# A change to a kernel

A Trainium2 kernel in Tile for eight cores. Each change is traced through the code before it is run; then its result is given, and at the end why.

## The inputs

From the reference program:

~~~python
D_MODEL = 1024
BATCH = 1
SEQ = 1024
DEPTH = 1
N_BRANCHES = 4
MIX_W = D_MODEL // 4
N_GROUPS = 4
GROUP_W = MIX_W // N_GROUPS
POOL_WINDOWS = (2, 4, 8, 16)
SHORT_CONV_K = 3
CONFORMER_CONV_K = 31
CHUNK = 128
COL_POOL = 0
COL_SCONV = MIX_W
COL_CONF = 4 * MIX_W
COL_GMLP = 6 * MIX_W
COL_GATE = 8 * MIX_W
IN_COLS = COL_GATE + N_BRANCHES * D_MODEL
MEM_LEN = 256
N_XA_HEADS = 4
XA_HEAD_DIM = D_MODEL // N_XA_HEADS
N_EXPERTS = 16
N_EXPERT_GROUPS = 4
EXPERTS_PER_GROUP = N_EXPERTS // N_EXPERT_GROUPS
GROUP_SCORE_TOPK = 2
TOP_K = 2
D_EXPERT = D_MODEL // 4
ALPHA = (2 * DEPTH) ** 0.25
BETA = (8 * DEPTH) ** -0.25
LN_EPS = 1e-5
kernel_name = 'hybrid_gated_pool_conv_gmlp_xattn_grouped_moe'
~~~

The reference program's inputs, by name, type and shape, before any split over the cores:

~~~text
x: bfloat16 [1, 1024, 1024]
mem: bfloat16 [1, 256, 1024]
w_in: bfloat16 [1, 1024, 6144]
b_gate: bfloat16 [1, 4096]
pool_w: bfloat16 [1, 4, 64, 64]
pool_scale: bfloat16 [1, 256]
sc_conv_w: bfloat16 [1, 3, 256]
cf_conv_w: bfloat16 [1, 31, 256]
cf_ln_g: bfloat16 [1, 256]
cf_ln_b: bfloat16 [1, 256]
gm_ln_g: bfloat16 [1, 256]
gm_ln_b: bfloat16 [1, 256]
gm_ws: bfloat16 [1, 4, 128, 128]
gm_bs: bfloat16 [1, 4, 128]
w_branch: bfloat16 [1, 4, 256, 1024]
w_out: bfloat16 [1, 1024, 1024]
ln1_g: bfloat16 [1, 1024]
ln1_b: bfloat16 [1, 1024]
xa_wq: bfloat16 [1, 1024, 1024]
xa_wkv: bfloat16 [1, 1024, 2048]
xa_wo: bfloat16 [1, 1024, 1024]
ln2_g: bfloat16 [1, 1024]
ln2_b: bfloat16 [1, 1024]
router_w: bfloat16 [1024, 16]
router_b: bfloat16 [16]
moe_w_gu: bfloat16 [1, 16, 1024, 512]
moe_w_down: bfloat16 [1, 16, 256, 1024]
ln3_g: bfloat16 [1, 1024]
ln3_b: bfloat16 [1, 1024]
~~~

## The kernel

This version passes the check below.

~~~python
import numpy as np
from contextlib import ExitStack
import concourse.bass as bass
from concourse import mybir
from concourse.libnrt import PhysicalAddress, get_dma_mask_from_physical, logical_to_physical_core_id
from concourse.kernels.custom_comms.operand import DstId, remote_transfer
from concourse.replica_groups import get_hbm_peer
F32 = mybir.dt.float32
I32 = mybir.dt.int32
BF16 = mybir.dt.bfloat16
ACT = mybir.ActivationFunctionType
ALU = mybir.AluOpType
AX = mybir.AxisListType
POOL = mybir.EngineType.Pool
FB = [mybir.EngineType.PE, mybir.EngineType.DVE, mybir.EngineType.Activation, mybir.EngineType.SP]
NCORES = 8
TOK = 128
D = 1024
HALO = 32
TH = TOK + HALO
TP = TH + TOK
NE = 16
CAP = 48
EPS = 1e-5
ALPHA = 2.0 ** 0.25
A2 = 2.0 * ALPHA
GROUPS = [list(range(8))]
def input_shard_spec():
    return {}
def _tables():
    import ml_dtypes
    per = np.ones((8, 128, 35), np.float32)
    for h in range(2):
        for p in range(128):
            win = (2, 4, 8, 16)[h * 2 + p // 64]
            per[:, p, h * 17 + 16] = 1.0 / win
            for t in range(16):
                per[0, p, h * 17 + t] = win / min(t + 1, win)
    per[0, :, 34] = 0.0
    tri = np.zeros((128, 128), np.float32)
    for t in range(128):
        tri[:t, t] = 1.0
        tri[t, t] = -128.0
    iota = np.tile(np.arange(CAP, dtype=np.float32) - 128.0, (128, 1))
    low = np.tile((np.triu(np.ones((4, 4), np.float32)) * 2.0 ** -126).reshape(1, 16), (128, 1))
    ident = np.eye(128, dtype=np.float32)
    hi = np.float32(ml_dtypes.bfloat16(A2))
    lo = np.float32(A2) - hi
    cst = np.concatenate([ident, ident * hi, ident * lo, tri, iota, low], axis=1).astype(ml_dtypes.bfloat16)
    return per, cst
def _phys(lg, slot):
    return logical_to_physical_core_id(lg, slot, trn_type="TRN2")
def kernel(tc, ins, outs):
    nc = tc.nc
    out = outs[0]
    V = nc.vector
    per_np, cst_np = _tables()
    per_d = nc.inline_tensor(per_np, name="per_tab")
    cst_d = nc.inline_tensor(cst_np, name="cst_tab")
    x = ins["x"][0]
    w_in = ins["w_in"][0].rearrange("(k p) n -> p k n", p=128)
    def wview(ap):
        return ap.rearrange("(k p) n -> p k n", p=128)
    def after(dma, dep):
        tc.add_manual_dep(dma.ins, dep.ins.name,
                          mybir.DependencyInfo(mybir.DependencyClass.Sync, mybir.DependencyReason.DATA),
                          reason="load order")
    def pair_send(cc, sem, dst, src):
        for arm in tc.SwitchCoreId([POOL], n=128):
            peer = get_hbm_peer(arm.pa)
            cc.remote_dma_fused([remote_transfer(dst_ids=[DstId(rid=peer.peer_routing_id, pnc=peer.peer_pid)],
                                                 dma_engine_mask=peer.peer_dma_mask, remote_sem=sem.sem, src=src, dst=dst)])
        cc.wait_inc(sem, 16, acquire=[dst])
    pid = nc.sync.partition_id()
    half = nc.sync.snap(pid % 2)
    prow = nc.sync.snap((pid + 7) % 8)
    peer = nc.sync.snap((pid + 1 + (pid % 2) * 6) % 8)
    with (
        tc.sbuf_pool(name="const", bufs=1) as cp,
        tc.sbuf_pool(name="wts", bufs=1) as wp,
        tc.sbuf_pool(name="act", bufs=1) as ap,
        tc.sbuf_pool(name="small", bufs=3) as sp,
        tc.psum_pool(name="ps", bufs=4) as ps,
        tc.psum_pool(name="psb", bufs=4) as psb,
        ExitStack() as ctx,
    ):
        def pst(shape, dt=F32):
            return ps.tile(shape, dt, tag="ps", name="ps")
        def pe_warm(n):
            p_ = pst([128, 512])
            for _ in range(n):
                nc.tensor.matmul(p_[:], lhsT=ident, rhs=cst[:, 0:512], start=True, stop=True)
        def pbk(n=512):
            return psb.tile([128, n], F32, tag="pb", name="pb")
        early = ExitStack()
        ep = early.enter_context(tc.sbuf_pool(name="early", bufs=1))
        es = early.enter_context(tc.sbuf_pool(name="esm", bufs=2))
        xo = ap.tile([128, D], BF16, name="xo")
        xh = ep.tile([HALO, D], BF16, name="xh")
        xp = ep.tile([128, D], BF16, name="xp")
        per = cp.tile([128, 35], F32, name="per")
        cst = cp.tile([128, 528 + CAP], BF16, name="cst")
        vr1 = cp.tile([68, 128], BF16, name="vr1")
        bgr = cp.tile([16, 128], BF16, name="bgr")
        vr2 = cp.tile([10, 128], BF16, name="vr2")
        vr3 = cp.tile([32, 128], BF16, name="vr3")
        ident, idhi, idlo, tri, iota = (cst[:, 0:128], cst[:, 128:256], cst[:, 256:384], cst[:, 384:512],
                                        cst[:, 512:512 + CAP])
        low = cst[:, 512 + CAP:528 + CAP]
        ws_in = cp.tile([128, 4, 128], BF16, name="ws_in")
        pw_in = cp.tile([128, 2, 64], BF16, name="pw_in")
        gmrow = cp.tile([1, 512], BF16, name="gmrow")
        memt = ep.tile([128, 2, D], BF16, name="memt")
        wk = ep.tile([128, 8, 128], BF16, name="wk")
        wv = ep.tile([128, 8, 128], BF16, name="wv")
        kvw = wview(ins["xa_wkv"][0])
        wout = wp.tile([128, 8, D], BF16, name="wout", tag="wout")
        wq = wp.tile([128, 8, D], BF16, name="wq", tag="wq")
        kv = ap.tile([128, 8, 512], BF16, name="kv")
        brP = ap.tile([128, 4, 2, 128], BF16, name="brP")
        mgR = ap.tile([128, 4, 128], BF16, name="mgR")
        l1b = cp.tile([128, 2, D], BF16, name="l1b")
        wbr = ep.tile([128, 4, 2, 512], BF16, name="wbr")
        def v128(ap_):
            return ap_.rearrange("(r c) -> r c", c=128)
        def load_in(c0, parts=1):
            t = ep.tile([128, 8, 512], BF16, name="w%d" % c0, tag="w%d" % c0)
            n = 8 // parts
            for q in range(parts):
                nc.sync.dma_start(out=t[:, q * n:q * n + n, :], in_=w_in[:, q * n:q * n + n, c0:c0 + 512])
            return t
        def load_gate(b, dep=None):
            t = ep.tile([128, 8, 512], BF16, name="wg%d" % b, tag=("wg0", "wg1", "w1024", "w1536")[b])
            d = nc.sync.dma_start(out=t[:], in_=w_in[:, :, bass.ds(half * 512 + (2048 + b * 1024), 512)])
            if dep is not None:
                after(d, dep)
            return t
        vpos = {"cf": 0, "sc": 62, "bg": 68, "cf_ln_g": 0, "cf_ln_b": 2, "pool_scale": 4, "gm_bs": 6,
                "ln1_g": 10, "ln1_b": 18, "ln2_g": 26, "ln2_b": 34}
        def vcol(nm, i):
            return vc2[:, vpos[nm] + i:vpos[nm] + i + 1]
        def scw(i):
            return vc1[:, 62 + i:63 + i]
        def rstd_of(mv, eps):
            ve = sp.tile([128, 1], F32, tag="ve", name="ve")
            V.tensor_scalar(ve[:], mv[:, 1:2], eps, None, ALU.add)
            rs = sp.tile([128, 1], F32, tag="rs", name="rs")
            nc.gpsimd.tensor_tensor(rs[:], ve[:], mhalf[:], ALU.pow)
            return rs
        cca = ctx.enter_context(ExitStack())
        ordered = ctx.enter_context(ExitStack())
        ordered.enter_context(tc.manual_schedule(engines={mybir.EngineType.PE, mybir.EngineType.DVE,
                                                          mybir.EngineType.Activation, mybir.EngineType.SP}))
        nc.scalar.dma_start(out=cst[:], in_=cst_d[:, :])
        nc.scalar.dma_start(out=vr1[0:62, :], in_=ins["cf_conv_w"][0].rearrange("k (h c) -> (k h) c", c=128))
        nc.scalar.dma_start(out=vr1[62:68, :], in_=ins["sc_conv_w"][0].rearrange("k (h c) -> (k h) c", c=128))
        nc.sync.dma_start(out=xh[:], in_=x[bass.ds(prow * TOK + (TOK - HALO), HALO), :])
        nc.sync.dma_start(out=xo[:], in_=x[bass.ds(pid * TOK, TOK), :])
        nc.sync.dma_start(out=per[:], in_=per_d[bass.ds(pid, 1), :, :].rearrange("a p t -> (a p) t"))
        w_cf = load_in(1024, 2)
        nc.sync.dma_start(out=bgr[:],
                          in_=ins["b_gate"][0].rearrange("(b h r c) -> h b r c", b=4, h=2, c=128)[bass.ds(half, 1)]
                          .rearrange("a b r c -> (a b) r c"))
        w_gm = load_in(1536)
        w_s2 = load_in(512)
        w_s1 = load_in(0)
        nc.sync.dma_start(out=xp[:], in_=x[bass.ds(peer * TOK, TOK), :])
        wgt = [load_gate(0)]
        nc.sync.dma_start(out=memt[:], in_=ins["mem"][0].rearrange("(a p) d -> p a d", p=128))
        for nm, n in (("cf_ln_g", 2), ("cf_ln_b", 2), ("pool_scale", 2)):
            nc.gpsimd.dma_start(out=vr2[vpos[nm]:vpos[nm] + n, :], in_=v128(ins[nm][0]))
        nc.gpsimd.dma_start(out=vr2[6:10, :], in_=ins["gm_bs"][0])
        nc.gpsimd.dma_start(out=ws_in[:], in_=ins["gm_ws"][0].rearrange("g t s -> t g s"))
        nc.gpsimd.dma_start(out=pw_in[:], in_=ins["pool_w"][0].rearrange("(h q) c d -> (q c) h d", q=2))
        nc.gpsimd.dma_start(out=gmrow[:, 0:256], in_=ins["gm_ln_g"][:, :])
        nc.gpsimd.dma_start(out=gmrow[:, 256:512], in_=ins["gm_ln_b"][:, :])
        ones1 = cp.tile([1, 128], BF16, name="ones1")
        V.memset(ones1[:], 1.0)
        mhalf = cp.tile([128, 1], F32, name="mhalf")
        V.memset(mhalf[:], -0.5)
        bd = cp.tile([128, 2, 128], BF16, name="bd")
        V.memset(bd[:], 0.0)
        warm = cp.tile([1, 1], F32, name="warm")
        nc.scalar.activation(warm[:], mhalf[0:1, :], ACT.Gelu_apprx_tanh)
        vps = pst([128, 68], BF16)
        nc.tensor.transpose(vps[:], vr1[0:68, :], ident[:68, :68])
        cfb = cp.tile([128, 62], BF16, name="cfb")
        nc.scalar.copy(cfb[:], vps[:, 0:62])
        vc1 = cp.tile([128, 68], F32, name="vc1")
        V.tensor_copy(vc1[:], vps[:])
        xT = ap.tile([128, 8, TP], BF16, name="xT")
        V.tensor_scalar(xh[:], xh[:], per[:HALO, 34:35], None, ALU.mult)
        for k in range(0, 8, 4):
            p1 = pst([128, 4, TH], BF16)
            for j in range(4):
                nc.tensor.transpose(p1[:, j, HALO:TH], xo[:, bass.ts(k + j, 128)], ident)
            for j in range(4):
                nc.tensor.transpose(p1[:, j, 0:HALO], xh[:, bass.ts(k + j, 128)], ident[:HALO, :HALO])
            if k:
                nc.scalar.copy(xT[:, k:k + 4, 0:TH], p1[:])
            else:
                V.tensor_copy(xT[:, k:k + 4, 0:TH], p1[:])
        diag = ep.tile([128, 62, 128], BF16, name="diag")
        nc.gpsimd.tensor_tensor(diag[:, 36:62, :], ident.rearrange("p (o c) -> p o c", o=1).to_broadcast([128, 26, 128]),
                                cfb[:, 36:62].rearrange("p (k o) -> p k o", o=1).to_broadcast([128, 26, 128]), ALU.mult)
        for k in range(24):
            V.tensor_scalar(diag[:, k, :], ident, vc1[:, k:k + 1], None, ALU.mult)
        cc = cca.enter_context(tc.collective(replica_groups=GROUPS, shared_outs=[kv[:], brP[:], mgR[:]], sems=3))
        s_kv, s_br, s_mg = cc.sems
        last_mm = [None]
        def proj2(wt, c, n=TH):
            p_ = pst([128, 2, n])
            for h in range(2):
                for k in range(8):
                    last_mm[0] = nc.tensor.matmul(p_[:, h, :], lhsT=wt[:, k, c + h * 128:c + h * 128 + 128],
                                                  rhs=xT[:, k, TH - n:TH], start=k == 0, stop=k == 7)
            return p_
        pb = proj2(w_cf, 256)
        pa = proj2(w_cf, 0)
        th = ep.tile([128, 2, TH], F32, name="th")
        nc.scalar.activation(th[:], pb[:], ACT.Tanh, scale=0.5)
        z = ep.tile([128, 2, TH], BF16, name="z")
        V.scalar_tensor_tensor(z[:], th[:], 1.0, pa[:], ALU.add, ALU.mult)
        for k in range(24, 36):
            V.tensor_scalar(diag[:, k, :], ident, vc1[:, k:k + 1], None, ALU.mult)
        puv = pst([128, 512])
        for k in range(8):
            nc.tensor.matmul(puv[:], lhsT=xT[:, k, HALO:TH], rhs=w_gm[:, k, :], start=k == 0, stop=k == 7)
        uv = ep.tile([128, 512], F32, name="uv")
        nc.scalar.activation(uv[:], puv[:], ACT.Gelu_apprx_tanh)
        st2 = sp.tile([128, 6], F32, tag="st", name="st")
        mv2 = sp.tile([128, 2], F32, tag="mv", name="mv")
        V.bn_stats(st2[:], uv[:, 256:512])
        V.bn_aggr(mv2[:], st2[:])
        rs2 = rstd_of(mv2, EPS)
        pcv = pst([128, 256])
        for h in range(2):
            for k in range(31):
                nc.tensor.matmul(pcv[:, h * 128:(h + 1) * 128], lhsT=z[:, h, 2 + k:2 + k + 128],
                                 rhs=diag[:, k * 2 + h, :], start=k == 0, stop=k == 30)
        pcg = proj2(w_s2, 256)
        got_s2 = last_mm[0]
        after(nc.sync.dma_start(out=wk[:], in_=kvw[:, :, bass.ds(pid * 128, 128)]), got_s2)
        after(nc.sync.dma_start(out=wv[:], in_=kvw[:, :, bass.ds(pid * 128 + 1024, 128)]), got_s2)
        wgt.append(load_gate(1, got_s2))
        for nm in ("ln1_g", "ln1_b", "ln2_g", "ln2_b"):
            o = vpos[nm] - 10
            after(nc.sync.dma_start(out=vr3[o:o + 8, :], in_=v128(ins[nm][0])), got_s2)
        cg = ep.tile([128, 2, TH], F32, name="cg")
        nc.scalar.copy(cg[:], pcg[:])
        pgb = pst([128, 512])
        nc.tensor.matmul(pgb[:], lhsT=ones1[:], rhs=gmrow[:], start=True, stop=True)
        gmb = ep.tile([128, 512], F32, name="gmb")
        nc.scalar.copy(gmb[:], pgb[:])
        wsm = ep.tile([128, 4, 128], BF16, name="wsm")
        wsT = ep.tile([128, 4, 128], BF16, name="wsT")
        nc.gpsimd.affine_select(wsm[:], ws_in[:], pattern=[[0, 4], [-1, 128]], compare_op=ALU.is_ge, fill=0.0,
                                base=0, channel_multiplier=1)
        pw = pst([128, 4, 128], BF16)
        for g in range(4):
            nc.tensor.transpose(pw[:, g, :], wsm[:, g, :], ident)
        nc.scalar.copy(wsT[:], pw[:])
        vps2 = pst([128, 10], BF16)
        nc.tensor.transpose(vps2[:], vr2[:], ident[:10, :10])
        vc2 = cp.tile([128, 42], F32, name="vc2")
        V.tensor_copy(vc2[:, 0:10], vps2[:])
        halfv = cp.tile([128, 4], F32, name="halfv")
        V.tensor_scalar(halfv[:], vc2[:, 0:4], 0.5, None, ALU.mult)
        vps3 = pst([128, 16], BF16)
        nc.tensor.transpose(vps3[:], bgr[:], ident[:16, :16])
        hbg = cp.tile([128, 16], F32, name="hbg")
        V.tensor_scalar(hbg[:], vps3[:], 0.5, None, ALU.mult)
        vn = ep.tile([128, 256], F32, name="vn")
        vb = ep.tile([128, 256], BF16, name="vb")
        V.tensor_scalar(vn[:], uv[:, 256:512], mv2[:, 0:1], rs2[:], ALU.subtract, ALU.mult)
        nc.gpsimd.tensor_tensor(vn[:], vn[:], gmb[:, 0:256], ALU.mult)
        nc.gpsimd.tensor_tensor(vb[:], vn[:], gmb[:, 256:512], ALU.add)
        pp_ = pst([128, 8, 128], BF16)
        for k in range(8):
            nc.tensor.transpose(pp_[:, k, :], xp[:, bass.ts(k, 128)], ident)
        nc.scalar.copy(xT[:, :, TH:TP], pp_[:])
        brT = ep.tile([128, 4, 2, 128], BF16, name="brT")
        st = sp.tile([128, 6], F32, tag="st", name="st")
        mv = sp.tile([128, 2], F32, tag="mv", name="mv")
        V.bn_stats(st[:], pcv[:])
        V.bn_aggr(mv[:], st[:])
        rs = rstd_of(mv, 4.0 * EPS)
        cn = ep.tile([128, 256], BF16, name="cn")
        V.tensor_scalar(cn[:], pcv[:], mv[:, 0:1], rs[:], ALU.subtract, ALU.mult)
        pbg = proj2(w_s2, 0, 128)
        bg = ep.tile([128, 2, 128], F32, name="bg")
        nc.scalar.copy(bg[:], pbg[:])
        psv = pst([128, 256])
        for g in range(4):
            nc.tensor.matmul(psv[:, g * 64:(g + 1) * 64], lhsT=wsT[:, g, :], rhs=vb[:, g * 64:(g + 1) * 64],
                             start=True, stop=True)
        dt_ = ep.tile([128, 256], BF16, name="dt_")
        for g in range(4):
            s_ = slice(g * 64, (g + 1) * 64)
            V.scalar_tensor_tensor(dt_[:, s_], psv[:, s_], vcol("gm_bs", g), uv[:, s_], ALU.add, ALU.mult)
        pct = pst([128, 2, 128], BF16)
        for h in range(2):
            nc.tensor.transpose(pct[:, h, :], cn[:, h * 128:(h + 1) * 128], ident)
        for h in range(2):
            yh = es.tile([128, 128], F32, tag="yh", name="yh")
            tn = es.tile([128, 128], F32, tag="tn", name="tn")
            nc.scalar.activation(tn[:], pct[:, h, :], ACT.Tanh, scale=halfv[:, h:h + 1], bias=halfv[:, 2 + h:3 + h])
            V.tensor_scalar(yh[:], pct[:, h, :], halfv[:, h:h + 1], halfv[:, 2 + h:3 + h], ALU.mult, ALU.add)
            V.scalar_tensor_tensor(brT[:, 2, h, :], tn[:], 1.0, yh[:], ALU.add, ALU.mult)
        pxs = proj2(w_s1, 256)
        pz = proj2(w_s1, 0)
        wgt.append(load_gate(2, last_mm[0]))
        pdt = pst([128, 2, 128], BF16)
        for h in range(2):
            nc.tensor.transpose(pdt[:, h, :], dt_[:, h * 128:(h + 1) * 128], ident)
        cx = ep.tile([128, 2, TH], F32, name="cx")
        V.tensor_tensor(cx[:], cg[:], pxs[:], ALU.mult)
        zp = ep.tile([128, 2, TH], F32, name="zp")
        nc.scalar.copy(zp[:], pz[:])
        nc.scalar.copy(brT[:, 3, :, :], pdt[:])
        for g in range(4):
            o = (g % 2) * 64
            nc.scalar.copy(bd[o:o + 64, g // 2, o:o + 64], pw_in[o:o + 64, g // 2, :])
        acc = ep.tile([128, 2, 128], F32, name="acc")
        for h in range(2):
            V.tensor_scalar(acc[:, h], cx[:, h, 30:158], scw(0 + h), None, ALU.mult)
            V.scalar_tensor_tensor(acc[:, h], cx[:, h, 31:159], scw(2 + h), acc[:, h], ALU.mult, ALU.add)
            V.scalar_tensor_tensor(acc[:, h], cx[:, h, 32:160], scw(4 + h), acc[:, h], ALU.mult, ALU.add)
        nc.gpsimd.tensor_tensor(brT[:, 1], acc[:], bg[:], ALU.mult)
        s2 = ep.tile([128, 2, TH], F32, name="s2")
        s4 = ep.tile([128, 2, TH], F32, name="s4")
        s8 = ep.tile([128, TH], F32, name="s8")
        S = ep.tile([128, 2, 128], F32, name="S")
        pl = ep.tile([128, 2, 128], BF16, name="pl")
        V.tensor_tensor(s2[:, :, 1:TH], zp[:, :, 1:TH], zp[:, :, 0:TH - 1], ALU.add)
        nc.scalar.copy(S[0:64, 0, :], s2[0:64, 0, 32:160])
        V.tensor_tensor(s4[:, :, 3:TH], s2[:, :, 3:TH], s2[:, :, 1:TH - 2], ALU.add)
        nc.scalar.copy(S[64:128, 0, :], s4[64:128, 0, 32:160])
        V.tensor_tensor(s8[:, 7:TH], s4[:, 1, 7:TH], s4[:, 1, 3:TH - 4], ALU.add)
        nc.scalar.copy(S[0:64, 1, :], s8[0:64, 32:160])
        V.tensor_tensor(S[64:128, 1, :], s8[64:128, 32:160], s8[64:128, 24:152], ALU.add)
        perv = per[:, 0:34].rearrange("p (h t) -> p h t", h=2)
        V.tensor_tensor(S[:, :, 0:16], S[:, :, 0:16], perv[:, :, 0:16], ALU.mult)
        pa_ = pst([128, 2, 128])
        for h in range(2):
            V.scalar_tensor_tensor(pl[:, h], S[:, h], per[:, h * 17 + 16:h * 17 + 17], zp[:, h, 32:160], ALU.mult, ALU.subtract)
        gts = []
        def gate(b, mid=None):
            wg = wgt[b]
            gt = ep.tile([128, 4, 256], F32, name="gt%d" % b)
            gts.append(gt)
            for jj in range(0, 4, 2):
                pg = pst([128, 2, 256])
                for j in range(2):
                    c = (jj + j) * 128
                    for k in range(8):
                        mm = nc.tensor.matmul(pg[:, j, :], lhsT=wg[:, k, c:c + 128], rhs=xT[:, k, HALO:TP],
                                              start=k == 0, stop=k == 7)
                for j in range(2):
                    i = b * 4 + jj + j
                    nc.scalar.activation(gt[:, jj + j, :], pg[:, j, :], ACT.Tanh, scale=0.5, bias=hbg[:, i:i + 1])
                if mid is not None and jj == 0:
                    mid()
            return mm
        macc = [ep.tile([128, 4, 128], F32, name="macc%d" % s) for s in range(2)]
        mgO = ap.tile([128, 4, 128], BF16, name="mgO")
        mgP = ap.tile([128, 4, 128], BF16, name="mgP")
        def term(b, s, j0=0, nj=4):
            br, mg = ((brT, mgO), (brP, mgP))[s]
            js = slice(j0, j0 + nj)
            pt = pst([128, nj, 128])
            for j in range(nj):
                c = (j0 + j) * 128
                for k in range(2):
                    nc.tensor.matmul(pt[:, j, :], lhsT=wbr[:, b, k, c:c + 128], rhs=br[:, b, k, :], start=k == 0, stop=k == 1)
            gsl = gts[b][:, js, s * 128:(s + 1) * 128]
            if b == 0:
                V.scalar_tensor_tensor(macc[s][:, js], gsl, 1.0, pt[:], ALU.add, ALU.mult)
            else:
                tm = es.tile([128, 4, 128], F32, tag="tm", name="tm")
                V.scalar_tensor_tensor(tm[:, 0:nj], gsl, 1.0, pt[:], ALU.add, ALU.mult)
                if b < 3:
                    nc.gpsimd.tensor_tensor(macc[s][:, js], macc[s][:, js], tm[:, 0:nj], ALU.add)
                else:
                    V.tensor_tensor(mg[:, js], macc[s][:, js], tm[:, 0:nj], ALU.add)
        g0 = gate(0)
        memT = ep.tile([128, 8, 256], BF16, name="memT")
        for a in range(2):
            for k in range(0, 8, 4):
                pm = pst([128, 4, 128], BF16)
                for j in range(4):
                    nc.tensor.transpose(pm[:, j, :], memt[:, a, bass.ts(k + j, 128)], ident)
                V.tensor_copy(memT[:, k:k + 4, a * 128:(a + 1) * 128], pm[:])
        for h in range(2):
            nc.tensor.matmul(pa_[:, h, :], lhsT=bd[:, h, :], rhs=pl[:, h, :], start=True, stop=True)
        for h in range(2):
            nc.scalar.activation(brT[:, 0, h, :], pa_[:, h, :], ACT.Identity, scale=vcol("pool_scale", h))
        pair_send(cc, s_br, brP[:], brT[:])
        for b in range(4):
            after(nc.sync.dma_start(out=wbr[:, b], in_=ins["w_branch"][0][b].rearrange("(k p) n -> p k n", p=128)[:, :, bass.ds(half * 512, 512)]), g0)
        wgt.append(load_gate(3, g0))
        kvs = ep.tile([128, 512], BF16, name="kvs")
        pk = pst([128, 256])
        for k in range(8):
            nc.tensor.matmul(pk[:], lhsT=wk[:, k, :], rhs=memT[:, k, :], start=k == 0, stop=k == 7)
        V.tensor_copy(kvs[:, 0:256], pk[:])
        pv = pst([128, 2, 128])
        for a in range(2):
            for k in range(8):
                nc.tensor.matmul(pv[:, a, :], lhsT=memT[:, k, a * 128:(a + 1) * 128], rhs=wv[:, k, :], start=k == 0, stop=k == 7)
        V.tensor_copy(kvs[:, 256:512], pv[:].rearrange("p a c -> p (a c)"))
        cc.remote_dma_broadcast_einops(kv[:], kvs[:], remote_sem=s_kv, repeat="R p f -> S p R f")
        cc.wait_inc(s_kv, 16, acquire=[kv[:]])
        vps4 = pst([128, 32], BF16)
        nc.tensor.transpose(vps4[:], vr3[:], ident[:32, :32])
        V.tensor_copy(vc2[:, 10:42], vps4[:])
        wov = ins["w_out"][0].rearrange("(k p) n -> p k n", p=128)
        wqv, wov2 = wview(ins["xa_wq"][0]), wview(ins["xa_wo"][0])
        g1 = gate(1)
        after(nc.sync.dma_start(out=wout[:, 0:4, :], in_=wov[:, bass.ds(half * 4, 4), :]), g1)
        after(nc.sync.dma_start(out=wout[:, 4:8, :], in_=wov[:, bass.ds(((pid + 1) % 2) * 4, 4), :]), g1)
        term(0, 0)
        g2 = gate(2)
        after(nc.sync.dma_start(out=wq[:, :, 0:512], in_=wqv[:, :, 0:512]), g2)
        term(0, 1)
        term(1, 0)
        term(1, 1)
        def mid3():
            term(2, 1)
            term(2, 0)
            term(3, 1, 0, 2)
            term(3, 0, 0, 2)
        gate(3, mid3)
        warm2 = cp.tile([1, 1], F32, name="warm2")
        nc.scalar.activation(warm2[:], gts[3][0:1, 3, 0:1], ACT.Exp, scale=0.0)
        term(3, 1, 2, 2)
        term(3, 0, 2, 2)
        pair_send(cc, s_mg, mgR[:], mgP[:])
        cca.close()
        pb1 = [pbk(), pbk()]
        for n in range(2):
            sl = slice(n * 512, (n + 1) * 512)
            nc.tensor.matmul(pb1[n][:], lhsT=idhi, rhs=xo[:, sl], start=True, stop=False)
            nc.tensor.matmul(pb1[n][:], lhsT=idlo, rhs=xo[:, sl], start=False, stop=False)
        for k0 in (0, 2):
            for n in range(2):
                sl = slice(n * 512, (n + 1) * 512)
                for k in range(k0, k0 + 2):
                    own_mg = nc.tensor.matmul(pb1[n][:], lhsT=mgO[:, k, :], rhs=wout[:, k, sl], start=False, stop=False)
        after(nc.sync.dma_start(out=wq[:, :, 512:1024], in_=wqv[:, :, 512:1024]), own_mg)
        for n in range(2):
            sl = slice(n * 512, (n + 1) * 512)
            for k in range(4):
                nc.tensor.matmul(pb1[n][:], lhsT=mgR[:, k, :], rhs=wout[:, 4 + k, sl], start=False, stop=k == 3)
        pe_warm(8)
        early.close()
        lp = ctx.enter_context(tc.sbuf_pool(name="late", bufs=1, reuse_waits="tile"))
        wo = lp.tile([128, 8, D], BF16, name="wo", tag="wo")
        wgu = lp.tile([128, 2, 8, 512], BF16, name="wgu")
        wdn = lp.tile([128, 2, 2, D], BF16, name="wdn")
        rw = lp.tile([128, 8, NE], BF16, name="rw")
        rb = lp.tile([1, NE], BF16, name="rb")
        l2b = lp.tile([128, 2, D], BF16, name="l2b")
        l3b = lp.tile([128, 2, D], BF16, name="l3b")
        gu_d = ins["moe_w_gu"][0]
        dn_d = ins["moe_w_down"][0]
        for i, nm in enumerate(("ln1_g", "ln1_b")):
            nc.sync.dma_start(out=l1b[:, i, :], in_=ins[nm][0].partition_broadcast(128))
        nc.sync.dma_start(out=wo[:], in_=wov2)
        nc.sync.dma_start(out=rw[:], in_=wview(ins["router_w"]))
        nc.sync.dma_start(out=rb[:], in_=ins["router_b"].rearrange("(a n) -> a n", a=1))
        for i, nm in enumerate(("ln2_g", "ln2_b")):
            nc.sync.dma_start(out=l2b[:, i, :], in_=ins[nm][0].partition_broadcast(128))
        for e in range(2):
            nc.sync.dma_start(out=wgu[:, e], in_=gu_d[bass.ds(pid * 2 + e, 1), :, :].rearrange("e (k p) n -> p (e k) n", p=128))
        nc.sync.dma_start(out=wdn[:], in_=dn_d[bass.ds(pid * 2, 2), :, :].rearrange("e (k p) n -> p e k n", p=128))
        for i, nm in enumerate(("ln3_g", "ln3_b")):
            nc.sync.dma_start(out=l3b[:, i, :], in_=ins[nm][0].partition_broadcast(128))
        def ln_stats(pb_, eps):
            st = sp.tile([128, 2, 6], F32, tag="lst", name="lst")
            for n in range(2):
                V.bn_stats(st[:, n, :], pb_[n][:])
            mv = sp.tile([128, 2], F32, tag="mv", name="mv")
            V.bn_aggr(mv[:], st[:].rearrange("p a b -> p (a b)"))
            rs = rstd_of(mv, eps)
            nb = sp.tile([128, 1], F32, tag="nb", name="nb")
            V.scalar_tensor_tensor(nb[:], mv[:, 0:1], -1.0, rs[:], ALU.mult, ALU.mult)
            return mv, rs, nb
        def norm_act(o, pb_, n, ln):
            sl = slice(n * 512, (n + 1) * 512)
            nc.scalar.activation(o[:, sl], pb_[n][:], ACT.Identity, scale=ln[1][:], bias=ln[2][:])
        def norm_quarters(o, pb_, ln):
            for j in range(2):
                sl = slice(j * 256, (j + 1) * 256)
                V.tensor_scalar(o[:, 512 + j * 256:768 + j * 256], pb_[1][:, sl], ln[0][:, 0:1], ln[1][:], ALU.subtract, ALU.mult)
                nc.scalar.activation(o[:, sl], pb_[0][:, sl], ACT.Identity, scale=ln[1][:], bias=ln[2][:])
        KORD = (4, 5, 0, 1, 6, 7, 2, 3)
        ln1 = ln_stats(pb1, 4.0 * EPS)
        x1n = lp.tile([128, D], BF16, name="x1n")
        norm_quarters(x1n, pb1, ln1)
        x1T = lp.tile([128, 8, 128], BF16, name="x1T")
        for q in range(4):
            p_ = pst([128, 2, 128], BF16)
            for j in range(2):
                nc.tensor.transpose(p_[:, j, :], x1n[:, bass.ts(KORD[2 * q + j], 128)], ident)
            for j in range(2):
                k = KORD[2 * q + j]
                if k < 3:
                    nc.scalar.activation(x1T[:, k, :], p_[:, j, :], ACT.Identity, scale=vcol("ln1_g", k), bias=vcol("ln1_b", k))
                else:
                    V.tensor_scalar(x1T[:, k, :], p_[:, j, :], vcol("ln1_g", k), vcol("ln1_b", k), ALU.mult, ALU.add)
        x1f = lp.tile([128, D], F32, name="x1f")
        x1hi = lp.tile([128, D], BF16, name="x1hi")
        x1lo = lp.tile([128, D], BF16, name="x1lo")
        for n in range(2):
            norm_act(x1f, pb1, n, ln1)
        for n in range(2):
            sl = slice(n * 512, (n + 1) * 512)
            nc.gpsimd.tensor_tensor(x1f[:, sl], x1f[:, sl], l1b[:, 0, sl], ALU.mult)
        for n in range(2):
            sl = slice(n * 512, (n + 1) * 512)
            nc.gpsimd.tensor_copy(x1hi[:, sl], x1f[:, sl])
            nc.gpsimd.tensor_tensor(x1lo[:, sl], x1f[:, sl], x1hi[:, sl], ALU.subtract)
        onec = lp.tile([128, 1], BF16, name="onec")
        nc.gpsimd.memset(onec[:], 1.0)
        onesf = lp.tile([1, 128], F32, name="onesf")
        nc.gpsimd.memset(onesf[:], 1.0)
        rwf = lp.tile([128, 8, NE], F32, name="rwf")
        nc.gpsimd.tensor_copy(rwf[:], rw[:])
        rwg = lp.tile([128, 8, NE], F32, name="rwg")
        o = vpos["ln2_g"]
        nc.gpsimd.tensor_tensor(rwg[:], rwf[:], vc2[:, o:o + 8].rearrange("p (k o) -> p k o", o=1).to_broadcast([128, 8, NE]), ALU.mult)
        rwh = lp.tile([128, 8, NE], BF16, name="rwh")
        rwl = lp.tile([128, 8, NE], BF16, name="rwl")
        nc.gpsimd.tensor_copy(rwh[:], rwg[:])
        nc.gpsimd.tensor_tensor(rwl[:], rwg[:], rwh[:], ALU.subtract)
        qT = lp.tile([128, 8, 128], BF16, name="qT")
        psc = {}
        nmx = sp.tile([128, 4], F32, tag="nmx", name="nmx")
        ssum = sp.tile([128, 4], F32, tag="ssum", name="ssum")
        rsum = sp.tile([128, 4], F32, tag="rsum", name="rsum")
        ex = lp.tile([128, 4, 256], BF16, name="ex")
        PT = lp.tile([128, 8, 128], BF16, name="PT")
        oT = lp.tile([128, 8, 128], BF16, name="oT")
        KQ = (4, 5, 0, 6, 1, 7, 2, 3)
        def q_(h):
            pq = pst([128, 2, 128])
            for j in range(2):
                c = (2 * h + j) * 128
                for k in KQ:
                    nc.tensor.matmul(pq[:, j, :], lhsT=wq[:, k, c:c + 128], rhs=x1T[:, k, :], start=k == KQ[0], stop=k == KQ[-1])
            V.tensor_scalar(qT[:, 2 * h:2 * h + 2, :], pq[:], 1.0 / 16.0, None, ALU.mult)
        def s_(h):
            hs = slice(h, h + 1)
            psc[h] = pbk(256)
            for j in range(2):
                nc.tensor.matmul(psc[h][:], lhsT=qT[:, 2 * h + j, :], rhs=kv[:, 2 * h + j, 0:256], start=j == 0, stop=j == 1)
            V.tensor_reduce(nmx[:, hs], psc[h][:], AX.X, ALU.max, negate=True)
            nc.scalar.activation(ex[:, h, :], psc[h][:], ACT.Exp, bias=nmx[:, hs], accum_out=ssum[:, hs])
        def sm_(h):
            hs = slice(h, h + 1)
            V.reciprocal(rsum[:, hs], ssum[:, hs])
            V.tensor_scalar(ex[:, h, :], ex[:, h, :], rsum[:, hs], 1.0 / ALPHA, ALU.mult, ALU.mult)
        def t_(h):
            pp = pst([128, 2, 128], BF16)
            for a in range(2):
                nc.tensor.transpose(pp[:, a, :], ex[:, h, a * 128:(a + 1) * 128], ident)
            nc.scalar.copy(PT[:, 2 * h:2 * h + 2, :], pp[:])
        def o_(h):
            po = pst([128, 2, 128])
            for j in range(2):
                for a in range(2):
                    nc.tensor.matmul(po[:, j, :], lhsT=kv[:, 2 * h + j, 256 + a * 128:384 + a * 128],
                                     rhs=PT[:, 2 * h + a, :], start=a == 0, stop=a == 1)
            V.tensor_copy(oT[:, 2 * h:2 * h + 2, :], po[:])
        pb2 = []
        def resid(n):
            sl = slice(n * 512, (n + 1) * 512)
            pb2.append(pbk())
            nc.tensor.matmul(pb2[n][:], lhsT=ones1[:], rhs=l1b[0:1, 1, sl], start=True, stop=False)
            nc.tensor.matmul(pb2[n][:], lhsT=ident, rhs=x1hi[:, sl], start=False, stop=False)
            nc.tensor.matmul(pb2[n][:], lhsT=ident, rhs=x1lo[:, sl], start=False, stop=False)
        q_(0)
        q_(1)
        s_(0)
        q_(2)
        s_(1)
        sm_(0)
        q_(3)
        s_(2)
        sm_(1)
        pe_warm(1)
        t_(0)
        s_(3)
        sm_(2)
        pe_warm(2)
        t_(1)
        o_(0)
        t_(2)
        o_(1)
        sm_(3)
        resid(0)
        t_(3)
        warm4 = cp.tile([1, 1], F32, name="warm4")
        nc.scalar.activation(warm4[:], ssum[0:1, 3:4], ACT.Sigmoid)
        o_(2)
        resid(1)
        prb = pst([1, NE])
        for k in range(8):
            nc.tensor.matmul(prb[:], lhsT=vcol("ln2_b", k), rhs=rwf[:, k, :], start=k == 0, stop=k == 7)
        crow = lp.tile([1, NE], F32, name="crow")
        V.tensor_tensor(crow[:], prb[:], rb[:], ALU.add)
        o_(3)
        for n in range(2):
            sl = slice(n * 512, (n + 1) * 512)
            for k in range(8):
                nc.tensor.matmul(pb2[n][:], lhsT=oT[:, k, :], rhs=wo[:, k, sl], start=False, stop=k == 7)
        pe_warm(8)
        identf = lp.tile([128, 128], F32, name="identf")
        nc.gpsimd.tensor_copy(identf[:], ident)
        ln2 = ln_stats(pb2, EPS / (ALPHA * ALPHA))
        x2f = lp.tile([128, D], F32, name="x2f")
        norm_quarters(x2f, pb2, ln2)
        x2n = lp.tile([128, D], BF16, name="x2n")
        for n in range(2):
            nc.gpsimd.tensor_copy(x2n[:, n * 512:(n + 1) * 512], x2f[:, n * 512:(n + 1) * 512])
        xhi = lp.tile([128, 8, 128], BF16, name="xhi")
        xlo = lp.tile([128, 8, 128], BF16, name="xlo")
        plg = pst([128, NE])
        nc.tensor.matmul(plg[:], lhsT=onesf[:], rhs=crow[:], start=True, stop=False)
        pT = [(pst([128, 256]) if q < 2 else pbk(256))[:].rearrange("p (k t) -> p k t", k=2) for q in range(4)]
        for i, k in enumerate(KORD):
            nc.tensor.transpose(pT[i // 2][:, i % 2, :], x2f[:, bass.ts(k, 128)], identf[:])
        for q in range(4):
            nc.scalar.copy(xhi[:, 2 * q:2 * q + 2, :], pT[q])
            V.tensor_tensor(xlo[:, 2 * q:2 * q + 2, :], pT[q], xhi[:, 2 * q:2 * q + 2, :], ALU.subtract)
        for i, k in enumerate(KORD):
            for r_ in (rwh, rwl):
                nc.tensor.matmul(plg[:], lhsT=xhi[:, i, :], rhs=r_[:, k, :], start=False, stop=False)
        for i, k in enumerate(KORD):
            nc.tensor.matmul(plg[:], lhsT=xlo[:, i, :], rhs=rwh[:, k, :], start=False, stop=i == 7)
        pe_warm(8)
        sc = lp.tile([128, 4, 4], F32, name="sc")
        nc.scalar.activation(sc[:].rearrange("p g e -> p (g e)"), plg[:], ACT.Sigmoid)
        warm3 = cp.tile([1, 1], F32, name="warm3")
        nc.scalar.activation(warm3[:], sc[0:1, 0, 0:1], ACT.Silu)
        def rank(v, g, name):
            d_ = lp.tile([128, g, 4, 4], F32, name="d" + name)
            t_ = lp.tile([128, g, 4, 4], F32, name="t" + name)
            r_ = lp.tile([128, g, 4], F32, name="r" + name)
            V.tensor_tensor(d_[:], v.rearrange("p g (o j) -> p g o j", o=1).to_broadcast([128, g, 4, 4]),
                            v.rearrange("p g (i o) -> p g i o", o=1).to_broadcast([128, g, 4, 4]), ALU.subtract)
            lw = low.rearrange("p (o i j) -> p o i j", o=1, i=4).to_broadcast([128, g, 4, 4])
            V.tensor_tensor(t_[:], d_[:], lw, ALU.is_ge)
            V.tensor_reduce(r_[:], t_[:], AX.X, ALU.add)
            return r_
        rk = rank(sc[:], 4, "e")
        top = lp.tile([128, 4, 4], F32, name="top")
        nc.gpsimd.tensor_scalar(top[:], rk[:], 1.5, None, ALU.is_lt)
        vals = lp.tile([128, 4, 4], F32, name="vals")
        V.scalar_tensor_tensor(vals[:], rk[:], 1.5, sc[:], ALU.is_lt, ALU.mult)
        gs = lp.tile([128, 1, 4], F32, name="gs")
        V.tensor_reduce(gs[:, 0, :], vals[:], AX.X, ALU.add)
        gr = rank(gs[:], 1, "g")
        first = gr[:, 0, :].rearrange("p (g o) -> p g o", o=1).to_broadcast([128, 4, 4])
        sel = lp.tile([128, NE], BF16, name="sel")
        V.scalar_tensor_tensor(sel[:].rearrange("p (g e) -> p g e", g=4), first, 0.5, top[:], ALU.is_lt, ALU.mult)
        ppos = pbk(NE)
        nc.tensor.matmul(ppos[:], lhsT=tri, rhs=sel[:], start=True, stop=True)
        pcnt = pbk(NE)
        nc.tensor.matmul(pcnt[0:1, :], lhsT=onec[:], rhs=sel[:], start=True, stop=True)
        S1 = [lp.tile([128, 8, CAP], BF16, name="S1%d" % e) for e in range(2)]
        pposv = ppos[:].rearrange("p (c e o) -> p e c o", e=2, o=1)
        def slots(e):
            V.tensor_tensor(S1[e][:], iota.rearrange("p (o j) -> p o j", o=1).to_broadcast([128, 8, CAP]),
                            pposv[:, e].to_broadcast([128, 8, CAP]), ALU.is_equal)
        xs = [lp.tile([128, 2, 8, 4, CAP], BF16, name="xs%d" % e) for e in range(2)]
        xr = [lp.tile([128, 2, 8, 4, CAP], BF16, name="xr%d" % e) for e in range(2)]
        yr = lp.tile([128, 8192], BF16, name="yr", tag="wo")
        yrv = [yr[:, 0:4096].rearrange("p (r c) -> p r c", r=8), yr[:, 4096:6144].rearrange("p (r c) -> p r c", r=8),
               yr[:, 6144:8192].rearrange("p (r c) -> p r c", r=8)]
        allo = wp.tile([128, 4, 7, 256], BF16, name="allo", tag="wq")
        ccb = ctx.enter_context(ExitStack())
        cc = ccb.enter_context(tc.collective(replica_groups=GROUPS, sems=11,
                                             shared_outs=[xr[0][:], xr[1][:], yr[:], allo[:]]))
        s_x, s_y, s_o = cc.sems[0:4], cc.sems[4:7], cc.sems[7:11]
        def dispatch(e, k, pool):
            kh, k4 = k // 4, k % 4
            p_ = pool()
            pv_ = p_[:, 0:8 * CAP].rearrange("p (s c) -> p s c", s=8)
            nc.tensor.matmul(pv_, lhsT=x2n[:, bass.ts(k, 128)], rhs=S1[e][:], start=True, stop=True)
            if k % 2:
                nc.scalar.activation(xs[e][:, kh, :, k4, :], pv_, ACT.Identity, scale=vcol("ln2_g", k), bias=vcol("ln2_b", k))
            else:
                V.tensor_scalar(xs[e][:, kh, :, k4, :], pv_, vcol("ln2_g", k), vcol("ln2_b", k), ALU.mult, ALU.add)
            if k4 == 3:
                sem = s_x[e * 2 + kh]
                cc.remote_dma_broadcast_einops(xr[e][:, kh].rearrange("p r k c -> p r (k c)"),
                                               xs[e][:, kh].rearrange("p s k c -> p s (k c)"),
                                               remote_sem=sem, rearrange="R p S f -> S p R f")
                cc.wait_inc(sem, 16, acquire=[xr[e][:, kh]])
        def full():
            return pst([128, 512])
        pf = []
        cols = [slice(h * 512 + q * 256, h * 512 + q * 256 + 256) for q in range(2) for h in range(2)]
        def pf_init():
            pf.extend([[pbk(256) for _ in range(2)] for _ in range(2)])
            for q in range(2):
                for h in range(2):
                    nc.tensor.matmul(pf[q][h][:], lhsT=ones1[:], rhs=l2b[0:1, 1, cols[q * 2 + h]], start=True, stop=False)
                    nc.tensor.matmul(pf[q][h][:], lhsT=ident, rhs=x2b[:, cols[q * 2 + h]], start=False, stop=False)
        x2b = lp.tile([128, D], BF16, name="x2b")
        cmax = lp.tile([1, 1], F32, name="cmax")
        flag = lp.tile([1, 1], I32, name="flag")
        for n in range(2):
            sl = slice(n * 512, (n + 1) * 512)
            nc.gpsimd.tensor_tensor(x2b[:, sl], x2f[:, sl], l2b[:, 0, sl], ALU.mult)
        cu = lp.tile([128, 4, 4], F32, name="cu")
        cuf = cu[:].rearrange("p g e -> p (g e)")
        csum = sp.tile([128, 1], F32, tag="cs", name="cs")
        comb = lp.tile([128, NE], F32, name="comb")
        V.scalar_tensor_tensor(cu[:], first, 0.5, vals[:], ALU.is_lt, ALU.mult)
        V.tensor_reduce(csum[:], cuf, AX.X, ALU.add)
        V.reciprocal(csum[:], csum[:])
        nc.gpsimd.tensor_scalar(comb[:], cuf, csum[:], 1.0 / ALPHA, ALU.mult, ALU.mult)
        ovw = lp.tile([128, NE], F32, name="ovw")
        slots(0)
        for k in range(4):
            dispatch(0, k, full)
        slots(1)
        V.tensor_reduce(cmax[:], pcnt[0:1, :], AX.X, ALU.max)
        V.scalar_tensor_tensor(ovw[:], ppos[:], float(CAP - 128), comb[:], ALU.is_ge, ALU.mult)
        for k in range(4, 8):
            dispatch(0, k, full)
        pf_init()
        for k in range(8):
            dispatch(1, k, full)
        combv = comb[:].rearrange("p (c e o) -> p e c o", e=2, o=1)
        G0 = lp.tile([128, 2, 8, 2, 64], BF16, name="G0")
        G = lp.tile([128, 2, 8, 128], BF16, name="G")
        nc.gpsimd.memset(G0[:], 0.0)
        for e in range(2):
            nc.gpsimd.tensor_tensor(G0[:, e, :, :, 0:CAP], S1[e][:].rearrange("p c (o j) -> p c o j", o=1).to_broadcast([128, 8, 2, CAP]),
                                    combv[:, e].rearrange("p c (o q) -> p c o q", o=1).to_broadcast([128, 8, 2, CAP]), ALU.mult)
        ysd = wp.tile([128, 8192], BF16, name="ysd", tag="wout")
        def g_transpose(e):
            for c in range(0, 8, 4):
                pgt = pst([128, 4, 128], BF16)
                for j in range(4):
                    nc.tensor.transpose(pgt[:, j, :], G0[:, e, c + j].rearrange("p h j -> p (h j)"), ident)
                nc.scalar.copy(G[:, e, c:c + 4, :], pgt[:])
        hT = lp.tile([128, 2, 2, 8, 64], BF16, name="hT")
        nc.gpsimd.memset(hT[:], 0.0)
        ysv = [ysd[:, 0:4096].rearrange("p (r c) -> p r c", r=8), ysd[:, 4096:6144].rearrange("p (r c) -> p r c", r=8),
               ysd[:, 6144:8192].rearrange("p (r c) -> p r c", r=8)]
        def y_send(i):
            cc.remote_dma_broadcast_einops(yrv[i], ysv[i], remote_sem=s_y[i], rearrange="R p S f -> S p R f")
            cc.wait_inc(s_y[i], 16, acquire=[yrv[i]])
        def combine(e, q, src, c0=0, c1=8):
            for c in range(c0, c1):
                for h in range(2):
                    hs = slice(h * 64, h * 64 + 64)
                    nc.tensor.matmul(pf[q][h][:], lhsT=G[hs, e, c, :], rhs=src[hs, c, :], start=False, stop=e == 1 and c == 7)
        for e in range(2):
            pgu = [pst([128, 8, CAP]) for _ in range(4)]
            for kh in range(2):
                for i in range(4):
                    c = (i % 2) * 256 + (i // 2) * 128
                    for k in range(4):
                        nc.tensor.matmul(pgu[i][:], lhsT=wgu[:, e, kh * 4 + k, c:c + 128], rhs=xr[e][:, kh, :, k, :],
                                         start=kh == 0 and k == 0, stop=kh == 1 and k == 3)
                    if kh and i % 2:
                        f = i // 2
                        sg = sp.tile([128, 8, CAP], F32, tag="sg", name="sg")
                        nc.scalar.activation(sg[:], pgu[i - 1][:], ACT.Silu)
                        V.tensor_tensor(hT[:, e, f, :, 0:CAP], sg[:], pgu[i][:], ALU.mult)
            g_transpose(e)
            if e == 0:
                V.tensor_scalar(flag[:], cmax[:], float(CAP), None, ALU.is_gt)
                for r_ in range(8):
                    p_ = pst([128, 512])
                    for f in range(2):
                        for h in range(2):
                            nc.tensor.matmul(p_[h * 64:h * 64 + 64, :], lhsT=hT[:, e, f, r_, :],
                                             rhs=wdn[:, e, f, h * 512:(h + 1) * 512], start=f == 0, stop=f == 1)
                    if r_ % 2:
                        V.tensor_copy(ysv[0][:, r_, :], p_[:])
                    else:
                        nc.scalar.copy(ysv[0][:, r_, :], p_[:])
                y_send(0)
            else:
                combine(0, 0, yrv[0][:, :, 0:256], 0, 4)
                for q in range(2):
                    for r_ in range(0, 8, 2):
                        p_ = pst([128, 2, 256])
                        for r2 in range(2):
                            for f in range(2):
                                for h in range(2):
                                    c = h * 512 + q * 256
                                    nc.tensor.matmul(p_[h * 64:h * 64 + 64, r2, :], lhsT=hT[:, e, f, r_ + r2, :],
                                                     rhs=wdn[:, e, f, c:c + 256], start=f == 0, stop=f == 1)
                        if r_ % 4:
                            V.tensor_copy(ysv[1 + q][:, r_:r_ + 2, :], p_[:])
                        else:
                            nc.scalar.copy(ysv[1 + q][:, r_:r_ + 2, :], p_[:])
                    y_send(1 + q)
                combine(0, 0, yrv[0][:, :, 0:256], 4, 8)
                combine(0, 1, yrv[0][:, :, 256:512])
        st = sp.tile([128, 4, 6], F32, tag="lst3", name="lst3", bufs=1)
        def stats(q):
            for h in range(2):
                V.bn_stats(st[:, q * 2 + h, :], pf[q][h][:])
        for q in range(2):
            if q:
                pe_warm(3)
            combine(1, q, yrv[1 + q])
            if q == 0:
                stats(0)
        over = nc.values_load(flag[0:1, 0:1], engines=FB, min_val=0, max_val=1)
        with tc.If(over > 0):
            x2T = x1hi[:].rearrange("p (k t) -> p k t", k=8)
            acc, hfT = x1f, x1lo[:, 0:256].rearrange("p (f t) -> p f t", f=2)
            sgf = sp.tile([128, 256], F32, tag="sgf", name="sgf", bufs=1)
            hf = sp.tile([128, 256], BF16, tag="hf", name="hf", bufs=1)
            wg_e = wgu[:, 0]
            wd_e = wdn[:, 0]
            V.memset(acc[:], 0.0)
            for k in range(8):
                p_ = pst([128, 128], BF16)
                nc.tensor.transpose(p_[:], x2n[:, bass.ts(k, 128)], ident)
                V.tensor_scalar(x2T[:, k, :], p_[:], vcol("ln2_g", k), vcol("ln2_b", k), ALU.mult, ALU.add)
            for e in range(NE):
                nc.sync.dma_start(out=wg_e, in_=wview(gu_d[e]))
                nc.sync.dma_start(out=wd_e, in_=wview(dn_d[e]))
                pg = pst([128, 512])
                for k in range(8):
                    nc.tensor.matmul(pg[:], lhsT=x2T[:, k, :], rhs=wg_e[:, k, :], start=k == 0, stop=k == 7)
                nc.scalar.activation(sgf[:], pg[:, 0:256], ACT.Silu)
                V.tensor_tensor(hf[:], sgf[:], pg[:, 256:512], ALU.mult)
                ph = pst([128, 2, 128], BF16)
                for f in range(2):
                    nc.tensor.transpose(ph[:, f, :], hf[:, bass.ts(f, 128)], ident)
                V.tensor_copy(hfT, ph[:])
                for n in range(2):
                    sl = slice(n * 512, (n + 1) * 512)
                    py = pst([128, 512])
                    for f in range(2):
                        nc.tensor.matmul(py[:], lhsT=hfT[:, f, :], rhs=wd_e[:, f, sl], start=f == 0, stop=f == 1)
                    V.scalar_tensor_tensor(acc[:, sl], py[:], ovw[:, e:e + 1], acc[:, sl], ALU.mult, ALU.add)
            for n in range(4):
                V.tensor_tensor(pf[n // 2][n % 2][:], pf[n // 2][n % 2][:], acc[:, cols[n]], ALU.add)
            stats(0)
        stats(1)
        mv = sp.tile([128, 2], F32, tag="mv", name="mv")
        V.bn_aggr(mv[:], st[:].rearrange("p a b -> p (a b)"))
        rs = rstd_of(mv, EPS / (ALPHA * ALPHA))
        x3g = lp.tile([128, D], F32, name="x3g")
        of = lp.tile([128, D], BF16, name="of")
        def shift(n):
            V.scalar_tensor_tensor(x3g[:, cols[n]], pf[n // 2][n % 2][:], mv[:, 0:1], l3b[:, 0, cols[n]], ALU.subtract, ALU.mult)
        def scale(n):
            V.scalar_tensor_tensor(of[:, cols[n]], x3g[:, cols[n]], rs[:], l3b[:, 1, cols[n]], ALU.mult, ALU.add)
        shift(0)
        shift(1)
        scale(0)
        scale(1)
        shift(2)
        scale(2)
        shift(3)
        scale(3)
        for arm in tc.SwitchCoreId([POOL], n=512):
            rank_ = arm.logical % 8
            slot = arm.node_id_4
            base = arm.logical - rank_
            if rank_:
                to = _phys(base, slot)
                pa = PhysicalAddress.from_phys(to)
                for n in range(4):
                    cc.remote_dma_fused([remote_transfer(
                        dst_ids=[DstId(rid=pa.rid, pnc=pa.pnc)],
                        dma_engine_mask=get_dma_mask_from_physical(arm.pa.phys, to), remote_sem=s_o[n].sem,
                        src=of[:, cols[n]], dst=allo[:, n, rank_ - 1, :])])
            else:
                m = sum(bin(get_dma_mask_from_physical(_phys(base + r_, slot), arm.pa.phys)).count("1")
                        for r_ in range(1, 8))
                for n in range(4):
                    cc.wait_inc(s_o[n], m, acquire=[allo[:, n]])
        with tc.If(pid == 0):
            def own(n):
                nc.sync.dma_start(out=out[0][0:128, cols[n]], in_=of[:, cols[n]])
            def other(n):
                nc.sync.dma_start(out=out[0][128:1024, cols[n]].rearrange("(r p) f -> p r f", p=128), in_=allo[:, n])
            own(0)
            own(1)
            other(0)
            own(2)
            own(3)
            for n in range(1, 4):
                other(n)
        ccb.close()
~~~

## The check

Each version is built for the chip and then run in the instruction-level simulator with its race detector on. The run must end, and the outputs must be finite and agree with the reference within bounds. A version can fail by a data race, a semaphore race, a deadlock, NaN or inf, wrong values, a read of memory that it has not written, or a refusal by the build. The simulator fills memory that was never written with NaN and refuses most reads of bytes that still belong to an earlier tile. Tile gives a tile its slot at its first write; tiles of one tag take their slots in the order in which the code first writes them, while other ready work may be reordered; a deadlock over slots is found when the kernel is built.

## Change 1, to the kernel above

~~~diff
--- before.py
+++ after.py
@@ -640,6 +640,10 @@
         for i, k in enumerate(KORD):
             nc.tensor.matmul(plg[:], lhsT=xlo[:, i, :], rhs=rwh[:, k, :], start=False, stop=i == 7)
         pe_warm(8)
+        x2b = lp.tile([128, D], BF16, name="x2b")
+        for n in range(2):
+            sl = slice(n * 512, (n + 1) * 512)
+            nc.gpsimd.tensor_tensor(x2b[:, sl], x2f[:, sl], l2b[:, 0, sl], ALU.mult)
         sc = lp.tile([128, 4, 4], F32, name="sc")
         nc.scalar.activation(sc[:].rearrange("p g e -> p (g e)"), plg[:], ACT.Sigmoid)
         warm3 = cp.tile([1, 1], F32, name="warm3")
@@ -669,6 +673,14 @@
         nc.tensor.matmul(ppos[:], lhsT=tri, rhs=sel[:], start=True, stop=True)
         pcnt = pbk(NE)
         nc.tensor.matmul(pcnt[0:1, :], lhsT=onec[:], rhs=sel[:], start=True, stop=True)
+        pf = [None, None]
+        cols = [slice(h * 512 + q * 256, h * 512 + q * 256 + 256) for q in range(2) for h in range(2)]
+        def pf_init(q):
+            pf[q] = [pbk(256) for _ in range(2)]
+            for h in range(2):
+                nc.tensor.matmul(pf[q][h][:], lhsT=ones1[:], rhs=l2b[0:1, 1, cols[q * 2 + h]], start=True, stop=False)
+                nc.tensor.matmul(pf[q][h][:], lhsT=ident, rhs=x2b[:, cols[q * 2 + h]], start=False, stop=False)
+        pf_init(0)
         S1 = [lp.tile([128, 8, CAP], BF16, name="S1%d" % e) for e in range(2)]
         pposv = ppos[:].rearrange("p (c e o) -> p e c o", e=2, o=1)
         def slots(e):
@@ -701,20 +713,8 @@
                 cc.wait_inc(sem, 16, acquire=[xr[e][:, kh]])
         def full():
             return pst([128, 512])
-        pf = []
-        cols = [slice(h * 512 + q * 256, h * 512 + q * 256 + 256) for q in range(2) for h in range(2)]
-        def pf_init():
-            pf.extend([[pbk(256) for _ in range(2)] for _ in range(2)])
-            for q in range(2):
-                for h in range(2):
-                    nc.tensor.matmul(pf[q][h][:], lhsT=ones1[:], rhs=l2b[0:1, 1, cols[q * 2 + h]], start=True, stop=False)
-                    nc.tensor.matmul(pf[q][h][:], lhsT=ident, rhs=x2b[:, cols[q * 2 + h]], start=False, stop=False)
-        x2b = lp.tile([128, D], BF16, name="x2b")
         cmax = lp.tile([1, 1], F32, name="cmax")
         flag = lp.tile([1, 1], I32, name="flag")
-        for n in range(2):
-            sl = slice(n * 512, (n + 1) * 512)
-            nc.gpsimd.tensor_tensor(x2b[:, sl], x2f[:, sl], l2b[:, 0, sl], ALU.mult)
         cu = lp.tile([128, 4, 4], F32, name="cu")
         cuf = cu[:].rearrange("p g e -> p (g e)")
         csum = sp.tile([128, 1], F32, tag="cs", name="cs")
@@ -732,7 +732,7 @@
         V.scalar_tensor_tensor(ovw[:], ppos[:], float(CAP - 128), comb[:], ALU.is_ge, ALU.mult)
         for k in range(4, 8):
             dispatch(0, k, full)
-        pf_init()
+        pf_init(1)
         for k in range(8):
             dispatch(1, k, full)
         combv = comb[:].rearrange("p (c e o) -> p e c o", e=2, o=1)
~~~

### Trace

Step 1. The diff in order.
- Hunk 1: `x2b` (`lp`, [128, 1024] BF16) and its two Pool multiplies move up, to just after `pe_warm(8)` and before `sc`. They touch `x2f`, `l2b[:, 0]` and `x2b`.
- Hunk 2: `pf = [None, None]`, `cols` and a per-q `pf_init(q)` are defined after the `pcnt` matmul, and `pf_init(0)` is called there. This touches tag "pb" of `psb` (4 buffers), `ones1`, `l2b[0:1, 1]`, `ident` and `x2b`.
- Hunk 3: the old definitions, the old `x2b` tile and its multiplies go away. `cmax` and `flag` stay.
- Hunk 4: `pf_init()` becomes `pf_init(1)`, after `dispatch(0, 7)`.

Step 2. Do the moved multiplies have their operands? The line is `nc.gpsimd.tensor_tensor(x2b[:, sl], x2f[:, sl], l2b[:, 0, sl], ALU.mult)`. `x2f` is written by `norm_quarters(x2f, pb2, ln2)`. That writes columns 512-767 and 768-1023 on VectorE, and 0-255 and 256-511 on ScalarE, so all 1024 are covered. This precedes the new place.

`l2b` is created right after `early.close()`, and both of its rows are loaded by the `ln2_g`, `ln2_b` DMA loop there. All three operands are in SBUF, so the Trainium skill's rule that GpSimd cannot touch PSUM is not in play. For n=0 the slice is 0:512, and for n=1 it is 512:1024. No later line writes `x2f` or `l2b`, so the earlier read sees the same bytes.

Step 3. Could the Pool work disturb its neighbours? Before it stand the `x2n` copies, which read `x2f` and write `x2n`. After it stands `top`, which needs `rk` from VectorE. Neither shares a written byte with `x2b`.

GpSimd is not in the `manual_schedule` set, so ready Pool work may be reordered, but the multiplies depend only on `x2f` and `l2b`. Neither waits on anything that `top` or `comb` makes. The page's warning that consecutive Pool instructions are no barrier between cores concerns partitions read by another core. Here each partition of `x2b` is made from the same partition of inputs written by VectorE, ScalarE and DMA. Closed.

Step 4. Are four "pb" slots enough once `pf[0]` is taken early? The first writes of the tag, in code order, run as follows.
- pb1[0], pb1[1]
- psc[0], psc[1], psc[2], psc[3]
- pb2[0], pb2[1]
- pT[2], pT[3]
- ppos, pcnt
- pf[0][0], pf[0][1], pf[1][0], pf[1][1]

As pairs of slots: pb1 gets 0 and 1; psc[0] and psc[1] get 2 and 3, psc[2] and psc[3] get 0 and 1; pb2 gets 2 and 3; pT[2], pT[3] get 0 and 1; ppos and pcnt get 2 and 3; pf[0] gets 0 and 1; pf[1] gets 2 and 3, in whichever order within a pair.

The order of first writes is the same as before, because ppos and pcnt already came ahead of all four `pf` tiles. Only the time of the first two moves.

Step 5. Can `pf_init(0)` obtain slots 0 and 1? Their holders are `pT[2]` and `pT[3]`. Their last readers are `nc.scalar.copy(xhi[...], pT[q])` and `V.tensor_tensor(xlo[...], pT[q], ...)` for q = 2 and 3. Both stand before the `plg` matmuls that use `xhi` and `xlo`, hence well before `sel` and the new call.

Neither reader waits on `pf[0]`. The release therefore comes without a cycle, and the TensorE write waits for those readers. That also keeps TensorE off a bank still being read, which is what the PSUM page's bank collision rule asks for.

Step 6. Can `pf_init(1)` obtain slots 2 and 3? `ppos` is read by `slots(0)`, `slots(1)` and `ovw`. `pcnt` is read by the `cmax` reduction. All four are VectorE lines printed before `for k in range(4, 8): dispatch(0, k, full)`.

`ovw` also needs `comb` on Pool, which comes from `cuf` and `csum`, both from `cu`, itself made from `gr` and `vals`. None of these depends on `pf`. Between the two calls the dispatches pass `full`, which is `pst`, so no fifth "pb" tile is requested while pf[0][0], pf[0][1], ppos and pcnt hold all four. The slot question ends without a deadlock.

Step 7. Does the in-order TensorE queue now block something that `x2b` needs? TensorE runs the `ppos` matmul, the `pcnt` matmul and then `pf_init(0)`, whose `rhs=x2b[:, cols[...]]` waits for Pool. `dispatch(0, 0)` follows behind it. Pool's multiplies wait for `x2f`, produced from `pb2`, and for the `l2b` DMA on SP. No TensorE instruction after `pf_init(0)` feeds either.

`slots(0)` on VectorE needs only `ppos`, issued ahead. No cycle, and none across cores either, since every input here is local and the collective's sends come later.

Step 8. Does the accumulation in `pf[0]` survive the longer wait? For q=0, h=0, `cols[0]` is 0:256; for h=1, `cols[1]` is 512:768. For q=1, `cols[2]` is 256:512 and `cols[3]` is 768:1024. Each tile is [128, 256] F32, 1 KiB per partition, padded to its own 2 KiB bank.

The first matmul has `start=True` over 128 partitions, and the second has `start=False`. The Trainium skill's PSUM page says a `first_mm` matmul clears written-bits of its own bank and quadrants only.

The matmuls in between are the dispatches on `ps` banks and `pf_init(1)` on slots 2 and 3, all other banks. The first `combine(0, 0, ...)` then finds bits set and adds. The last has `stop=e == 1 and c == 7`, unchanged. The sum is the same terms in the same order per tile.

Step 9. Are the names whole? `pf[q] = [...]` inside `pf_init` assigns an element of the outer list, so no local name is made. `pf[q][h]`, `pf[n // 2][n % 2]` and `cols[n]` later read the same structure. Neither name is rebound between. `combine` first runs after both calls, so no `None` is indexed. `x2b` is made once, ahead of `pf_init(0)`.

Step 10. Does the moved tile change space or reuse? `x2b` remains one 2 KiB per partition tile of its own tag in `lp`, bufs=1, so the pool's total does not grow. The late tiles made after it may shift, but `early.close()` precedes all of `lp`, and `reuse_waits="tile"` leaves the waits to Tile. The early tiles' readers are all earlier in the code, so waits on them point backwards.

Tiles shared with the other cores, `xr`, `yr` and `allo`, are entered through the later `tc.collective`, which stands after the moved lines. Every core builds the same order. No fault here.

Step 11. Weighing: no place yields a fault. The riskiest new access is the early TensorE write of `pf[0]` while `ppos` and `pcnt` still live. It is closed by the `xlo` reads that free the `pT` slots, and by `dispatch(0, k, full)` drawing on `ps`. The forecast is that the version passes, with a little doubt left for the shifted addresses of the late tiles.

Verdict before the run: it passes the check (chance of passing: 92 in 100).

### Result

The version passed the check.

## Why change 1 passed

A near version read memory that it had not written, or went out of bounds:

~~~text
concourse.bass_interp.WorkerFailure: Worker process crashed during simulation: 1 (exit code 1), 2 (exit code 1), 3 (exit code 1), 4 (exit code 1), 5 (exit code 1), 6 (exit code 1), 7 (exit code 1), 8 (exit code 1)
Worker 1 raised RuntimeError: Attempt to read data for sbuf tensor x2b_1545 (id: 141) accessed memory that's potentially conflicting with
- wg1_388 (line 133, id: 48)
(The other workers' errors are in this exception's `raised`, and on stderr.)
~~~

From that version to this one:

~~~diff
--- before.py
+++ after.py
@@ -642,4 +642,7 @@
         pe_warm(8)
         x2b = lp.tile([128, D], BF16, name="x2b")
+        for n in range(2):
+            sl = slice(n * 512, (n + 1) * 512)
+            nc.gpsimd.tensor_tensor(x2b[:, sl], x2f[:, sl], l2b[:, 0, sl], ALU.mult)
         sc = lp.tile([128, 4, 4], F32, name="sc")
         nc.scalar.activation(sc[:].rearrange("p g e -> p (g e)"), plg[:], ACT.Sigmoid)
@@ -713,7 +716,4 @@
         cmax = lp.tile([1, 1], F32, name="cmax")
         flag = lp.tile([1, 1], I32, name="flag")
-        for n in range(2):
-            sl = slice(n * 512, (n + 1) * 512)
-            nc.gpsimd.tensor_tensor(x2b[:, sl], x2f[:, sl], l2b[:, 0, sl], ALU.mult)
         cu = lp.tile([128, 4, 4], F32, name="cu")
         cuf = cu[:].rearrange("p g e -> p (g e)")
~~~

The rule comes from the checker's statement and the message: most reads of a tile's bytes, a matmul's `rhs` among them, are refused unless code already issued has written them, and until its first write a tile does not own its slot. The place most easily broken is the early `pf_init(0)`, whose second matmul takes `rhs=x2b[:, cols[q * 2 + h]]`. It is kept right by the moved `nc.gpsimd.tensor_tensor(x2b[:, sl], x2f[:, sl], l2b[:, 0, sl], ALU.mult)`. Its two trips fill columns 0 to 511 and 512 to 1023 ahead of that call, so Tile has a write on which to make TensorE wait.

The near version already had the `x2b` tile call moved up, but left this loop after `cmax` and `flag`, below `pf_init(0)`. Creating the tile wrote nothing, so the matmul read bytes last used by `wg1`, an `ep` tile whose pool is closed by `early.close()`. The message names `x2b_1545` and `wg1_388` but no instruction; the `ident` matmul of `pf_init(0)` is the only line above the loop that reads `x2b`. The differing lines only move the loop.

In the kernel before the change the multiplies stood above the single `pf_init()`. The PSUM side holds too: `pf[0]` reuses the "pb" buffers of `pT[2]` and `pT[3]`, whose last reads come before `ppos`.

The trace in hindsight. The forecast was right. Step 2, with step 9's remark that `x2b` is made ahead of `pf_init(0)`, decided it: all 1024 columns of `x2f` and `l2b` exist, and the product precedes its reader. Step 8 is false in part: "The matmuls in between are the dispatches on `ps` banks and `pf_init(1)`". Before `combine(0, 0, ...)` there also run the `pgu` matmuls, the `g_transpose` transposes and the down-projections into `p_`. All of them use `pst`, so no `pf[0]` bank is touched and the conclusion stands. Step 4's order of first writes recounts correctly. The pass settles for the simulator the doubt in step 11 about shifted addresses; no chip run was made.

To carry over. When a consumer is moved earlier, check that the instructions writing its operand move above it as well; moving the `tile()` call alone leaves the read on another tile's bytes.
